# A change to a kernel

A Trainium2 kernel in Tile. Each change is traced through the code before it is run; then its result is given, and at the end why.

## The inputs

From the reference program:

~~~python
D_MODEL = 1024
BATCH = 1
SEQ = 1024
DEPTH = 1
N_MIXERS = 4
QBLOCK = 128
NORM_EPS = 1e-6
NEG_BIG = -1e30
F32 = jnp.float32
DA_HEADS = 8
DA_HEAD_DIM = 64
DA_IN_WIDTH = 3 * DA_HEADS * 2 * DA_HEAD_DIM
NSA_HEADS = 16
NSA_KV_GROUPS = 2
NSA_HEAD_DIM = 64
NSA_QBLOCK = 64
CMP_BLOCK = 32
CMP_STRIDE = 16
CMP_HIDDEN = 256
SEL_BLOCK = 64
N_SELECT = 8
WINDOW = 512
NSA_IN_WIDTH = NSA_HEADS * NSA_HEAD_DIM + 6 * NSA_KV_GROUPS * NSA_HEAD_DIM + 3 * NSA_HEADS
GDN_HEADS = 8
GDN_HEAD_DIM = 128
GDN_CHUNK = 64
GDN_IN_WIDTH = 4 * GDN_HEADS * GDN_HEAD_DIM + 2 * GDN_HEADS
CONV_WIDTH = 4
LRU_WIDTH = D_MODEL
LRU_BLOCKS = 4
LRU_C = 8.0
N_GROUPS = 4
EXPERTS_PER_GROUP = 4
N_EXPERTS = N_GROUPS * EXPERTS_PER_GROUP
TOP_K_IN_GROUP = 2
D_EXPERT = 512
kernel_name = 'hybrid_interleaved_diffattn_nsa_gdn_rglru_hmoe'
~~~

The reference program's inputs, by name, type and shape:

~~~text
x: float32 [1, 1024, 1024]
norm_mix: float32 [1, 1024]
norm_ffn: float32 [1, 1024]
da_w_in: float32 [1, 1024, 3072]
da_q_norm: float32 [1, 64]
da_k_norm: float32 [1, 64]
da_lambda_q1: float32 [1, 64]
da_lambda_k1: float32 [1, 64]
da_lambda_q2: float32 [1, 64]
da_lambda_k2: float32 [1, 64]
da_subln: float32 [1, 128]
da_w_out: float32 [1, 1024, 1024]
nsa_w_in: float32 [0, 1024, 1840]
nsa_q_norm: float32 [0, 64]
nsa_k_norm: float32 [0, 3, 64]
nsa_cmp_pos: float32 [0, 2, 32, 64]
nsa_cmp_w1: float32 [0, 2, 2048, 256]
nsa_cmp_w2: float32 [0, 2, 256, 64]
nsa_w_out: float32 [0, 1024, 1024]
gdn_w_in: float32 [0, 1024, 4112]
gdn_conv_w: float32 [0, 4, 3072]
gdn_a_log: float32 [0, 8]
gdn_dt_bias: float32 [0, 8]
gdn_out_norm: float32 [0, 128]
gdn_w_out: float32 [0, 1024, 1024]
lru_w_in: float32 [0, 1024, 2048]
lru_conv_w: float32 [0, 4, 1024]
lru_conv_b: float32 [0, 1024]
lru_w_a: float32 [0, 4, 256, 256]
lru_b_a: float32 [0, 1024]
lru_w_x: float32 [0, 4, 256, 256]
lru_b_x: float32 [0, 1024]
lru_lambda: float32 [0, 1024]
lru_w_out: float32 [0, 1024, 1024]
moe_w_group: float32 [1, 1024, 4]
moe_b_group: float32 [1, 4]
moe_w_router: float32 [1, 1024, 16]
moe_b_router: float32 [1, 16]
moe_w_gate: float32 [1, 16, 1024, 512]
moe_w_up: float32 [1, 16, 1024, 512]
moe_w_down: float32 [1, 16, 512, 1024]
~~~

## The kernel

This version passes the check below. Parts that the changes do not touch are left out, as marked.

~~~python
from contextlib import ExitStack
import concourse.bass as bass
import concourse.tile as tile
from concourse import mybir
from concourse._compat import with_exitstack
F32 = mybir.dt.float32
F32R = mybir.dt.float32r
BF = mybir.dt.bfloat16
I32 = mybir.dt.int32
AF = mybir.ActivationFunctionType
OP = mybir.AluOpType
AX = mybir.AxisListType
PSUM = bass.MemoryType.PSUM
DRAM = bass.MemoryType.DRAM
T = 1024
D = 1024
H = 8
NT = T // 128
NK = D // 128
LAMBDA_INIT = 0.2
EPS = 1e-6
NE = 16
FE = 512
CAP = 140
REM = CAP - 128
XW = D + NE
RSQRT_MAGIC = 0x5F3759DF
@with_exitstack
def trunk_layer_kernel(ctx, tc, a, out):
    nc = tc.nc
    vec, act, pool, pe, sp = nc.vector, nc.scalar, nc.gpsimd, nc.tensor, nc.sync
    ctx.enter_context(tc.manual_schedule())
    cst = ctx.enter_context(tc.tile_pool(name="cst", bufs=1))
    dram = ctx.enter_context(tc.tile_pool(name="dram", bufs=1, space=DRAM))
    def f(ap):
        return ap.bitcast(F32)
    uid = [0]
    def rsqrt(src, n, pl, tag, eng=None, bufs=2):
        eng = eng or pool
        t = pl.tile([128, 2, n], F32, name="rs_" + tag, bufs=bufs)
        y, u = t[:, 0], t[:, 1]
        eng.tensor_scalar(y.bitcast(I32), src.bitcast(I32), -0.5, float(RSQRT_MAGIC), op0=OP.mult, op1=OP.add)
        for _ in range(3):
            eng.tensor_mul(u, y, y)
            if eng is pool:
                eng.tensor_mul(u, u, src)
                eng.tensor_scalar(u, u, -0.5, 1.5, op0=OP.mult, op1=OP.add)
                eng.tensor_mul(y, y, u)
            else:
# ... lines 50 to 55 stand in the diff
                       base=0, channel_multiplier=-1)
    o_dram = dram.tile([H - 2, 128, T], F32, name="o_dram")
    xn_dram = dram.tile([T, XW], F32, name="xn_dram")
    xin = a["x"].rearrange("b (t p) d -> (b t) p d", p=128)
    w_in = a["da_w_in"].rearrange("o (c p) (s h e) -> p (o c) s h e", p=128, s=3, h=H)
    big = ctx.enter_context(tc.tile_pool(name="big", bufs=1))
    wp = ctx.enter_context(tc.tile_pool(name="wp", bufs=11))
    def big_tile(shape, dt, name, apart=False):
        return big.tile(shape, dt, name=name, tag="b8x" if apart else "b8", bufs=2 if apart else 6)
    def w_tile(shape, dt, name):
        return wp.tile(shape, dt, name=name, tag="w")
    rt = ctx.enter_context(tc.tile_pool(name="rt", bufs=1))
    wr = rt.tile([128, NK, 20], F32, name="wr")
    b20 = rt.tile([128, 20], F32, name="b20")
    gcol = rt.tile([128, NK], F32, name="gcol")
    ramp = rt.tile([128, 4], F32, name="ramp")
# ... lines 72 to 77 stand in the diff
    thr = rt.tile([128, 8], F32, name="thr")
    rank1 = rt.tile([128, NT, NE], F32, name="rank1")
    cnt1 = rt.tile([128, NE], F32, name="cnt1")
    ia = rt.tile([128, NE, 4], F32, name="ia")
    ir = rt.tile([128, 4, 4], F32, name="ir")
    gidx = rt.tile([128, NE + 4], I32, name="gidx")
    sidx = rt.tile([128, NE + 4], I32, name="sidx")
    nround = rt.tile([128, 1], I32, name="nround")
    def routing_constants():
        with nc.allow_non_contiguous_dma(reason="small vectors"):
            sp.dma_start(gcol, a["norm_ffn"].rearrange("o (c p) -> p (o c)", p=128))
            sp.dma_start(wr[:, :, 0:4], a["moe_w_group"].rearrange("o (c p) g -> p (o c) g", p=128))
            sp.dma_start(wr[:, :, 4:20], a["moe_w_router"].rearrange("o (c p) g -> p (o c) g", p=128))
            for n, lo, k in (("moe_b_group", 0, 4), ("moe_b_router", 4, 16)):
                sp.dma_start(b20[:, lo:lo + k], bass.AP(tensor=a[n].tensor, offset=a[n].offset,
                                                          ap=[[0, 128], [1, k]]))
        pool.tensor_mul(wr, wr, gcol[:, :, None].to_broadcast([128, NK, 20]))
# ... lines 95 to 100 stand in the diff
        pool.memset(ones, 1.0)
        pool.affine_select(before, ones, pattern=[[1, 128]], compare_op=OP.is_gt, fill=0.0,
                           base=0, channel_multiplier=-1)
        pool.memset(rmask, 1.0)
        pool.affine_select(rmask, rmask, pattern=[[-REM, 4]], compare_op=OP.is_ge, fill=0.0,
                           base=0, channel_multiplier=1)
        pool.affine_select(rmask, rmask, pattern=[[REM, 4]], compare_op=OP.is_ge, fill=0.0,
                           base=REM - 1, channel_multiplier=-1)
        pool.iota(tokp[:, :, 0], pattern=[[1, NT]], base=0, channel_multiplier=0, **imp)
        pool.iota(tokp[:, :, 1], pattern=[[0, NT]], base=0, channel_multiplier=1, **imp)
        pool.memset(tokp[:, :, 2:4], 1.0)
        pool.memset(cnt1, 1.0)
    order = [4 * j + b for b in range(4) for j in range(4)]
    FIRST, REST = order[:2], (range(1, 4), range(5, NE))
    def index_masks(t):
        pm = w_tile([128, NE * CAP], BF, "pm")
        def main(e):
            vec.tensor_scalar(pm[:, e * 128:e * 128 + 128], slot1[:, :128], rank1[:, t, e:e + 1], None,
                              op0=OP.is_equal)
        def rem():
            vec.tensor_tensor(pm[:, NE * 128:].rearrange("p (b j s) -> p b j s", b=4, j=4),
                              slot1[:, None, None, 128:].to_broadcast([128, 4, 4, REM]),
                              rank1[:, t].rearrange("p (j b) -> p b j", b=4)[:, :, :, None].to_broadcast([128, 4, 4, REM]),
                              op=OP.is_equal)
        return pm, [lambda e=e: main(e) for e in FIRST] + [rem] + [lambda e=e: main(e) for r in REST for e in r]
    def index_add(t, pm, ps_pool, tag, first, part=None, bufs=1):
        ps = ps_pool.tile([128, NE + 4, 4], F32, name="ix", tag=tag, bufs=bufs)
        parts = {None: [range(NE)], 0: [range(e, e + 1) for e in FIRST], 1: REST}[part]
# ... lines 129 to 131 left out
        if part != 1:
            for b in range(4):
                m = NE * 128 + b * 4 * REM
                pe.matmul(ps[:4 * REM, NE + b], lhsT=pm[:, m:m + 4 * REM], rhs=tokp[:, t], start=True, stop=True)
        if first:
            vec.tensor_copy(ia, ps[:, :NE])
            vec.tensor_copy(ir[:4 * REM], ps[:4 * REM, NE:])
            return
        for r in parts:
            es = slice(r[0], r[-1] + 1)
            vec.tensor_add(ia[:, es], ps[:, es], ia[:, es])
        if part != 1:
            vec.tensor_add(ir[:4 * REM], ps[:4 * REM, NE:], ir[:4 * REM])
    def gather_index(lo, hi):
        src, p = (ia[:, lo:hi], 128) if hi <= NE else (ir, 4 * REM)
        u = rt.tile([128, NE], F32, name="ixu", bufs=2)[:p, :hi - lo]
        vec.scalar_tensor_tensor(u, src[:p, :, 0], 128.0, src[:p, :, 1], op0=OP.mult, op1=OP.add)
        vec.tensor_copy(gidx[:p, lo:hi], u)
    def scatter_index():
        for p, lo, n, src in ((128, 0, NE, ia), (4 * REM, NE, 4, ir)):
            u = rt.tile([128, 2, NE], F32, name="ixs", bufs=2)
            tok, d = u[:p, 0, :n], u[:p, 1, :n]
            vec.scalar_tensor_tensor(tok, src[:p, :, 0], 128.0, src[:p, :, 1], op0=OP.mult, op1=OP.add)
            vec.tensor_scalar(d, src[:p, :, 2], dump[:p, 1:2], dump[:p, 0:1], op0=OP.mult, op1=OP.add)
# ... lines 156 to 158 left out
    psS = es_ps.enter_context(tc.tile_pool(name="psS", bufs=2, space=PSUM))
    psQ = es_ps.enter_context(tc.tile_pool(name="psQ", bufs=1, space=PSUM))
    att = es_att.enter_context(tc.tile_pool(name="att", bufs=1))
    bias = att.tile([128, T], F32, name="bias")
    pool.iota(bias, pattern=[[1, T]], base=-(T - 128), channel_multiplier=-1,
              allow_small_or_imprecise_dtypes=True)
    pool.affine_select(bias, bias, pattern=[[-1, T]], compare_op=OP.is_ge, fill=-1e30,
                       base=T - 128, channel_multiplier=1)
# ... lines 167 to 177 left out
    def split_w(h, c):
# ... lines 179 to 184 left out
        act.activation(wh, r, AF.Copy, scale=g)
        vec.scalar_tensor_tensor(wl, r, g, f(wh), op0=OP.mult, op1=OP.subtract)
    xt, RX = {}, {}
    def load_x(t):
        xt[t] = w_tile([128, D], F32, "xraw")
        sp.dma_start(xt[t], xin[t])
    def norm_x(tiles, eng):
        n = len(tiles)
        ss = att.tile([128, 2], F32, name="ssx", bufs=2)[:, :n]
        for i, t in enumerate(tiles):
            sq = att.tile([128, D], F32, name="sqx", tag="pdT", bufs=2)
            act.activation(sq, xt[t], AF.Square, accum_out=ss[:, i:i + 1])
        eng.tensor_scalar(ss, ss, 1.0 / D, EPS, op0=OP.mult, op1=OP.add)
        r = rsqrt(ss, n, att, f"x{n}", eng, 8)
        for i, t in enumerate(tiles):
            RX[t] = r[:, i:i + 1]
    def transpose_x(t):
        x = xt[t]
        hT[t] = big_tile([128, 2, NK, 128], F32R, "hT", t < 2)
        both = []
        if t % 2 and t < 4:
            p8 = psS.tile([128, NK, 128], F32, name="tp8", tag="sc")
        for g in range(2):
            ps = p8[:, 4 * g:4 * g + 4] if t % 2 and t < 4 else psQ.tile([128, 4, 128], F32, name="tp", bufs=2)
# ... lines 209 to 212 left out
        for ps, hh, hl in both:
            act.activation(hh, ps, AF.Copy)
        for ps, hh, hl in both:
            vec.tensor_sub(hl, ps, f(hh))
    gm8 = att.tile([NK, 128], F32, name="gm8")
    sp.dma_start(gm8, a["norm_mix"].rearrange("o (c p) -> (o c) p", p=128))
    gm = att.tile([128, NK], F32, name="gm")
# ... lines 220 to 224 left out
    for al in ALS:
        for c in range(2):
            other = slice(64 * (1 - c), 64 * (2 - c))
            vec.tensor_scalar(al[other, c], ident[other, None, :].to_broadcast([64, 2, 128]), 0.0, None, op0=OP.mult)
    QK, SS = {}, {}
    LEAD = 4
    def qkv(h, t, part):
        if part == 0:
            if h == 0 and t < LEAD and t % 2:
                qkv.ps = psQ.tile([128, 384], F32, name="qkv", tag="po", bufs=1)
            elif (8 * h + t >= LEAD and (t - LEAD) % NT in (0, 2)):
                qkv.ps = psS.tile([128, 384], F32, name="qkv", tag="sc")
            else:
                qkv.ps = psQ.tile([128, 384], F32, name="qkv", tag="qkv", bufs=1)
        ps = qkv.ps
# ... lines 240 to 243 left out
        if part == 1:
            rs = RX[t]
# ... lines 246 to 249 left out
            act.activation(qk.rearrange("p a b -> p (a b)"), ps[:, :256], AF.Copy, scale=rs)
            v = att.tile([128, 2, 128], F32R, name="vHL", bufs=13)
            vb = att.tile([128, 128], BF, name="vb", bufs=13)
            VV[h, t] = v, vb
            act.activation(v[:, 0], ps[:, 256:], AF.Copy, scale=rs)
            vec.scalar_tensor_tensor(v[:, 1], ps[:, 256:], rs, f(v[:, 0]), op0=OP.mult, op1=OP.subtract)
            sq = att.tile([128, 4, 64], F32, name="sqk")
            act.activation(sq.rearrange("p a b -> p (a b)"), qk.rearrange("p a b -> p (a b)"), AF.Square)
            vec.tensor_reduce(SS[h, t // 2][:, t % 2], sq, axis=AX.X, op=OP.add)
            act.activation(vb, f(v[:, 0]), AF.Copy)
    QN = {}
    def qk_norm(h, p):
        ss = SS.pop((h, p)).rearrange("p a b -> p (a b)")
        pool.tensor_scalar(ss, ss, 1.0 / 64, EPS, op0=OP.mult, op1=OP.add)
        rs = rsqrt(ss, 8, att, "qk").rearrange("p (a b) -> p a b", a=2)
# ... lines 265 to 267 left out
        for j in range(2):
            pool.tensor_mul(qn[:, j], qk[:, j], rs[:, j][:, :, None].to_broadcast([128, 4, 64]))
    def qk_transpose(h, p):
# ... lines 271 to 276 left out
        q, k = (psQ.tile([128, 2, 128], F32, name="tp", bufs=2) for _ in range(2))
# ... lines 278 to 283 left out
        half = slice(0, 64), slice(64, 128)
        def kmt(part, c):
            return km[part, c, 2 * p * 128:(2 * p + 2) * 128].rearrange("p (j n) -> p j n", j=2)
        for c, (a, b) in enumerate((half, half[::-1])):
            act.activation(kmt(a, c), k[a], AF.Copy)
        for c, (a, b) in enumerate((half, half[::-1])):
            act.activation(ahp[a, c], q[a], AF.Copy, scale=gq[a, 0:1])
        for c, (a, b) in enumerate((half, half[::-1])):
            vec.tensor_sub(kmt(b, c), k[a], f(kmt(a, c)))
        for c, (a, b) in enumerate((half, half[::-1])):
            vec.scalar_tensor_tensor(alp[a, c], q[a], gq[a, 0:1], f(ahp[a, c]), op0=OP.mult, op1=OP.subtract)
            act.activation(ahp[b, c], f(ahp[a, c]), AF.Copy)
    S, SC, PDT, OU, SM = {}, {}, {}, {}, {}
    def scores(h, t):
# ... lines 298 to 302 left out
        if h not in SM:
            SM[h] = att.tile([128, NT, 4], F32, name="sm", bufs=2)
        sm = SM[h][:, t]
        nm = att.tile([128, 2], F32, name="nm", bufs=2)
        tiles = []
        for c in range(2):
            if n == 2 or c == 0:
                p2 = psS.tile([128, 2, 512], F32, name="sc")
            ps = p2 if n == 2 else p2[:, c:c + 1]
            tiles.append(ps)
            for k in range(n):
                ks = slice(k * wc, (k + 1) * wc)
# ... lines 315 to 317 left out
    def biased(h, t, c):
        st, sm, nm, tiles, n, wc, w = SC[h, t]
        sv = st[c][:, :w].rearrange("p (n w) -> p n w", n=n)
        bv = bias[:, T - w:].rearrange("p (n w) -> p n w", n=n)
        vec.tensor_tensor_reduce(sv, tiles[c][:, :n, :wc], bv, -1.0, 3e38, OP.add, OP.min, nm[:, c:c + 1])
    def expo(h, t, c):
        st, sm, nm, tiles, n, wc, w = SC[h, t]
        act.activation(st[c][:, :w], st[c][:, :w], AF.Exp, scale=-1.0, bias=nm[:, c:c + 1],
                       accum_out=sm[:, c:c + 1])
    def combine(h, t):
        st, sm, nm, tiles, n, wc, w = SC.pop((h, t))
        vec.reciprocal(sm[:, 2:3], sm[:, 1:2])
        vec.scalar_tensor_tensor(sm[:, 3:4], sm[:, 0:1], nlam, sm[:, 2:3], op0=OP.mult, op1=OP.mult)
        vec.scalar_tensor_tensor(st[0][:, :w], st[1][:, :w], sm[:, 3:4], st[0][:, :w],
                                 op0=OP.mult, op1=OP.add)
    def pd_transpose(h, t):
        st = S.pop((h, t))
        ph = att.tile([128, NT, 128], F32R, name="pdH", tag="pdT", bufs=2)
        pl = att.tile([128, NT, 128], BF, name="pdL", bufs=2)
        PDT[h, t] = ph, pl
        for g in range(0, t + 1, 4):
            n = min(4, t + 1 - g)
            ps = psQ.tile([128, 4, 128], F32, name="tp", tag="po" if t < 4 else "tp", bufs=1 if t < 4 else 2)
            for k in range(n):
                pe.transpose(ps[:, k], st[:, (g + k) * 128:(g + k + 1) * 128], ident)
            act.activation(ph[:, g:g + n], ps[:, :n], AF.Copy)
            vec.tensor_sub(pl[:, g:g + n], ps[:, :n], f(ph[:, g:g + n]))
    def pv(h, t):
        if h not in OU:
            OU[h] = {}, att.tile([128, NT], F32, name="sso", bufs=2)
# ... lines 348 to 351 left out
        ps = psQ.tile([128, 2, 128], F32, name="po", bufs=1)
# ... lines 353 to 364 left out
        vec.tensor_reduce(o, ps.rearrange("p a b -> p b a"), axis=AX.X, op=OP.add)
# ... lines 366 to 368 left out
    def o_norm(h):
        ou, sso = OU[h]
        sm = SM.pop(h)
        e = att.tile([128, 2, NT], F32, name="epso")
        pool.tensor_mul(e[:, 0], sm[:, :, 0], sm[:, :, 0])
        pool.tensor_scalar(e[:, 0], e[:, 0], EPS, None, op0=OP.mult)
        pool.tensor_scalar(e[:, 1], sso, 1.0 / 128, None, op0=OP.mult)
        pool.tensor_add(e[:, 0], e[:, 0], e[:, 1])
        r = rsqrt(e[:, 0], NT, att, "o")
        for g in range(2):
            pool.tensor_mul(ou[g], ou[g], r[:, 4 * g:4 * g + 4, None].to_broadcast([128, 4, 128]))
    def o_transpose(h):
        ou, sso = OU.pop(h)
        oT = att.tile([128, T], F32, name="oT")
        for g in range(2):
            ps = psQ.tile([128, 4, 128], F32, name="tp", bufs=2)
            for k in range(4):
                pe.transpose(ps[:, k], ou[g][:, k], ident)
            act.activation(oT[:, 512 * g:512 * g + 512], ps.rearrange("p a b -> p (a b)"), AF.Copy,
                           scale=sub08)
# ... lines 389 to 391 left out
    wo, ot, xr, ORAW = {}, {}, {}, {}
    w_out = a["da_w_out"].rearrange("o (c p) d -> p (o c) d", p=128)
    o_view = o_dram.rearrange("h e t -> e h t")
    def load_gain():
        R["gain"] = w_tile([128, D], F32, "gffn")
        g = a["norm_ffn"]
        sp.dma_start(R["gain"], bass.AP(tensor=g.tensor, offset=g.offset, ap=[[0, 128], [1, D]]))
# ... lines 399 to 402 left out
    def split_wout(k):
        wo[k] = big_tile([128, 2, 2, 512], F32R, "wo", k < 2)
        r = wo.pop(("r", k))
        act.activation(wo[k][:, 0], r, AF.Copy)
        (pool if k == NK - 1 else vec).tensor_sub(wo[k][:, 1], r, f(wo[k][:, 0]))
# ... lines 408 to 410 left out
    def load_res(t):
        xr[t] = w_tile([128, D], F32, "xres")
        sp.dma_start(xr[t], xin[t])
    def prep_o(t):
# ... lines 415 to 417 left out
        for dst, src in ((slice(0, H - 2), r), (slice(H - 2, H - 1), ON[H - 2][:, None, t * 128:(t + 1) * 128])):
            act.activation(oh[:, dst], src, AF.Copy)
            vec.tensor_sub(ol[:, dst], src, f(oh[:, dst]))
        ot[t] = oh, ol
    def o_norm1(t):
# ... lines 423 to 426 left out
        pool.tensor_scalar(e[:, 0:1], e[:, 0:1], EPS, None, op0=OP.mult)
        pool.tensor_scalar(e[:, 1:2], sso[:, t:t + 1], 1.0 / 128, None, op0=OP.mult)
        pool.tensor_add(e[:, 0:1], e[:, 0:1], e[:, 1:2])
        r = rsqrt(e[:, 0:1], 1, att, "o1")
        o = ou[t // 4][:, t % 4]
        pool.tensor_scalar(o, o, r, None, op0=OP.mult)
    def o_transpose1(t):
        ou, sso = OU[H - 1]
        oh, ol = ot[t]
        ps = psQ.tile([128, 4, 128], F32, name="tp", bufs=2)
        pe.transpose(ps[:, 0], ou[t // 4][:, t % 4], ident)
        act.activation(oh[:, H - 1], ps[:, 0], AF.Copy, scale=sub08)
        vec.scalar_tensor_tensor(ol[:, H - 1], ps[:, 0], sub08, f(oh[:, H - 1]),
                                 op0=OP.mult, op1=OP.subtract)
    def out_proj(t, half, c0=0, c1=NK):
        if c0 == 0:
            if t < 4 or half == 0:
                out_proj.ps = psQ.tile([128, 512], F32, name="op", tag="qkv", bufs=1)
            else:
                out_proj.ps = psS.tile([128, 512], F32, name="op", tag="sc")
        ps = out_proj.ps
        oh, ol = ot[t]
        hs = slice(512 * half, 512 * half + 512)
        for c in range(c0, c1):
            for o, w in ((oh, 0), (oh, 1), (ol, 0)):
                pe.matmul(ps, lhsT=o[:, c], rhs=wo[4 * half + c // 2][:, w, c % 2],
                          start=(c == 0 and o is oh and w == 0), stop=(c == NK - 1 and o is ol))
        if c1 == NK:
            vec.tensor_add(xr[t][:, hs], ps, xr[t][:, hs])
    R = {}
    def square(t, half=None):
        if t not in R:
            R[t] = w_tile([128, XW], F32, "xn"), rt.tile([128, 2], F32, name="ss2", bufs=2)
        xn, ss = R[t]
        cs, k = (slice(0, D), 0) if half is None else (slice(512 * half, 512 * half + 512), half)
        junk = xn[:, cs] if half is None else R["T", t][0][:, 4:].rearrange("p a b -> p (a b)")
        act.activation(junk, xr[t][:, cs], AF.Square, accum_out=ss[:, k:k + 1])
    def residual(t):
        ot.pop(t)
        x2 = xr[t]
        sp.dma_start(out[t * 128:(t + 1) * 128], x2)
        if t == 0:
            sp.dma_start(out[T:], x2)
        square(t)
# ... lines 471 to 479 stand in the diff
                xT = att.tile([128, NK, 128], F32, name="x2T", tag="pdT", bufs=2)
            else:
                xT = w_tile([128, NK, 128], F32, "x2T")
            R["T", t] = xT, psS.tile([128, NK, 128], F32, name="tp8", tag="sc")
        xT, ps = R["T", t]
        for k in range(4 * halves[0], 4 * halves[-1] + 4):
            pe.transpose(ps[:, k], xr[t][:, k * 128:(k + 1) * 128], ident)
        for g in halves:
            act.activation(xT[:, 4 * g:4 * g + 4], ps[:, 4 * g:4 * g + 4], AF.Copy)
    def logits(t, c0=0, c1=NK):
        if c0 == 0:
            R["l", t] = psQ.tile([128, 32], F32, name="lg", tag="tp", bufs=2)
        for c in range(c0, c1):
            pe.matmul(R["l", t][:, :20], lhsT=R["T", t][0][:, c], rhs=wr[:, c], start=(c == 0), stop=(c == NK - 1))
    fill = []
    class Interleaved:
        def __getattr__(self, name):
            def call(*args, **kw):
                r = getattr(nc.vector, name)(*args, **kw)
                if fill:
                    fill.pop(0)()
                return r
            return call
    def flush():
        while fill:
            fill.pop(0)()
    def route(t):
        if t >= 0:
            logits(t)
# ... lines 509 to 577 stand in the diff
        pe.matmul(ps[:, :16], lhsT=before, rhs=sv, start=True, stop=True)
        pe.matmul(ps[:, 16:], lhsT=ones, rhs=sv, start=True, stop=True)
        r = rt.tile([128, NE], F32, name="rk1", bufs=2)
        vec.tensor_add(r, ps[:, :16], cnt1)
        vec.tensor_mul(rank1[:, t], r, sv)
        vec.tensor_add(cnt1, ps[:, 16:], cnt1)
        R["pm", t], todo = index_masks(t)
        fill.extend(todo)
    def route_i(t, part=None, tag="po"):
        index_add(t, R["pm", t], psQ, tag, t == 0, part, 2 if tag == "tp" else 1)
    def load_params():
        load_params.lqk = lqk = w_tile([128, 4, 64], F32, "lqk")
        with nc.allow_non_contiguous_dma(reason="small vectors"):
            for i, n in enumerate(("da_lambda_q1", "da_lambda_k1", "da_lambda_q2", "da_lambda_k2")):
                sp.dma_start(lqk[:, i], bass.AP(tensor=a[n].tensor, offset=a[n].offset, ap=[[0, 128], [1, 64]]))
            for i, n in enumerate(("da_q_norm", "da_k_norm")):
                for s in range(2):
                    sp.dma_start(gq[64 * s:64 * s + 64, i:i + 1], a[n].rearrange("o d -> d o"))
            sp.dma_start(sub08, a["da_subln"].rearrange("o d -> d o"))
    def lambda_and_gains():
        ld = att.tile([128, 2], F32, name="ld")
        lqk = load_params.lqk
        lj = w_tile([128, 64], F32, "lj")
        for i in range(2):
            vec.tensor_tensor_reduce(lj, lqk[:, 2 * i], lqk[:, 2 * i + 1], 1.0, 0.0, OP.mult, OP.add, ld[:, i:i + 1])
        act.activation(ld, ld, AF.Exp)
        vec.scalar_tensor_tensor(nlam, ld[:, 1:2], -LAMBDA_INIT, ld[:, 0:1], op0=OP.add, op1=OP.subtract)
        vec.scalar_tensor_tensor(gq[:, 0:1], gq[:, 0:1], 0.125, gq[:, 1:2], op0=OP.mult, op1=OP.mult)
        vec.tensor_scalar(sub08, sub08, 1.0 - LAMBDA_INIT, None, op0=OP.mult)
# ... lines 607 to 612 left out
    ps = psQ.tile([128, 4, 128], F32, name="tp", bufs=2)
    for _ in range(8):
        pe.matmul(ps[:, 1], lhsT=ident, rhs=ident, start=True, stop=True)
    pe.transpose(ps[:, 0, :NK], gm8, ident[:NK, :NK])
    vec.tensor_copy(gm, ps[:, 0, :NK])
    transpose_x(0)
    for c in range(NK):
        split_w(0, c)
    norm_x([0, 1], pool)
    def on(f_, g, *args):
        if 0 <= g < NT * H:
            f_(g // NT, g % NT, *args)
    def on1(f_, t, *args):
        if 0 <= t < NT:
            f_(t, *args)
    E0, LATE = NT * H - LEAD, 5
    def more_tokens(q):
        if q + 2 < NT:
# ... lines 631 to 633 left out
            if q + 5 < NT:
                load_x(q + 5)
    def crossings(g, h, t):
        if g % 2 and 0 <= g + 1 < NT * H:
            qk_transpose((g + 1) // NT, (g + 1) % NT // 2)
        if t == 4 and 0 < h < H - 1:
            o_transpose(h - 1)
    for g in range(-LEAD, E0 + LATE):
        h, t = divmod(g, NT)
        q = g + LEAD
        e = g - E0
        if t == 0 and 0 <= h < H:
            vec.tensor_scalar(bias, bias, 0.5, None, op0=OP.mult)
# ... lines 647 to 654 left out
        on(qkv, q, 0)
# ... lines 656 to 669 left out
        if 0 < e + NT < NT - 1:
            c = e + NT - 1
            split_wout(c)
            if c + 4 < NK:
# ... lines 674 to 692 left out
        on(qkv, q, 1)
# ... lines 694 to 696 left out
        if q % 2 and q < NT * H:
            qk_norm(q // NT, q % NT // 2)
# ... lines 699 to 713 left out
        if g == E0 - NT - 1:
            load_gain()
            for c in range(4):
                load_wout(c)
        if e == -1:
            for c in (NK - 2, NK - 1):
                split_wout(c)
            o_transpose1(0)
            load_o(1)
            load_res(0)
        on1(o_norm1, g - 1 - NT * (H - 1))
    def late(e):
        out_proj(e, 0, 0, 4)
        route_x(e - 1)
        route_i(e - 3, None, "tp")
        route_r(e - 2)
        flush()
        if e == LATE:
            prep_o(e + 1)
            o_transpose1(e + 1)
            load_o(e + 2)
        if e + 1 < NT:
            load_res(e + 1)
        out_proj(e, 0, 4, NK)
        route(e - 1)
        out_proj(e, 1)
# ... lines 740 to 745 stand in the diff
        route_r(t - 2)
        flush()
        out_proj(t, 0, 4, NK)
        start(0)
        route(t - 1)
        start(1)
        out_proj(t, 1, 0, 4)
# ... lines 753 to 763 stand in the diff
        route_x(t, (1,))
        logits(t, 4)
# ... lines 766 to 781 stand in the diff
            fill.pop(0)()
        route_i(t, 0)
        for e in FIRST:
# ... lines 785 to 797 stand in the diff
                gather_index(r[0], r[-1] + 1)
            scatter_index()
        es_ps.close()
        return other_experts
    late(LATE)
    prep_o(LATE + 2)
    o_transpose1(LATE + 2)
    es_att.close()
    wg = a["moe_w_gate"].rearrange("o e (p c) f -> p (o e) c f", p=128)
    wu = a["moe_w_up"].rearrange("o e (p c) f -> p (o e) c f", p=128)
    wd = a["moe_w_down"].rearrange("o e (c p) d -> p (o e) c d", p=128)
    def moe_round(index):
        with ExitStack() as es:
            mo = es.enter_context(tc.tile_pool(name="mo", bufs=1))
            tiles = [(0, 0), (0, 1)]
            for n in range(NE - 1):
                tiles += [(n, 2), (n, 3), (n + 1, 0), (n + 1, 1), (n, 4), (n, 5)]
            tiles[-2:-2] = [(NE - 1, 2), (NE - 1, 3)]
            tiles += [(NE - 1, 4), (NE - 1, 5)]
            LA, NR = 4, 8
            raw, full, WH, WL, X, Y, HX, XR, YR = {}, {}, {}, {}, {}, {}, {}, {}, {}
            def load(g, queue=sp):
                if g >= len(tiles):
                    return
                n, k = tiles[g]
                e = order[n]
                src = wd[:, e, :, 512 * (k - 4):512 * (k - 4) + 512] if k >= 4 else \
                    (wg, wu)[k // 2][:, e, 4 * (k % 2):4 * (k % 2) + 4]
                if g == NR - 1:
                    raw[g] = [w_tile([128, 2, 512], F32, "raw") for _ in range(2)]
                    for i, r in enumerate(raw[g]):
                        sp.dma_start(r, src[:, 2 * i:2 * i + 2])
                    return
                if (g - (g >= NR)) % (NR - 1) < 5:
                    r = mo.tile([128, 4, 512], F32, name="raw", bufs=5)
                else:
                    r = big_tile([128, 4, 512], F32, "raw", True)
                queue.dma_start(r, src)
                raw[g] = r[:, :2], r[:, 2:]
                full[g] = r
            def split_h(g):
                if g < len(tiles):
                    WH[g] = big_tile([128, 4, 512], F32R, "mH")
                    if g in full:
                        act.activation(WH[g], full[g], AF.Copy)
                        return
                    for i, r in enumerate(raw[g]):
                        act.activation(WH[g][:, 2 * i:2 * i + 2], r, AF.Copy)
            def split_l(g):
                if g < len(tiles):
                    WL[g] = mo.tile([128, 4, 512], BF, name="mL", bufs=4)
                    if g in full:
                        vec.tensor_sub(WL[g], full[g], f(WH[g]))
                        return
                    for i, r in enumerate(raw[g]):
                        vec.tensor_sub(WL[g][:, 2 * i:2 * i + 2], r, f(WH[g])[:, 2 * i:2 * i + 2])
            def gather(n):
                e = order[n]
                x = w_tile([128, XW], F32, "xg")
                pool.indirect_dma_start(out=x, out_offset=None, in_=xn_dram[:, :],
                                        in_offset=bass.IndirectOffsetOnAxis(ap=gidx[:, e:e + 1], axis=0))
                X["g", n] = x
            def gather_rem(b):
                x = w_tile([128, XW], F32, "xgr")
                pool.indirect_dma_start(out=x[:4 * REM], out_offset=None, in_=xn_dram[:, :],
                                        in_offset=bass.IndirectOffsetOnAxis(ap=gidx[:4 * REM, NE + b:NE + b + 1], axis=0))
                X["gr", b] = x
            def xpose_rem(b):
                x = X["gr", b]
                if b == 0:
                    p = ps.tile([128, NK, 4 * REM], F32, name="tp0", tag="gu", bufs=3)
                else:
                    p = ps.tile([128, NK, 4 * REM], F32, name="tp", bufs=2)
                for c in range(NK):
                    pe.transpose(p[:, c], x[:4 * REM, c * 128:(c + 1) * 128], ident[:4 * REM, :4 * REM])
                xr = mo.tile([128, NK, 4 * REM], F32, name="xr")
                act.activation(xr, p, AF.Copy)
                cr = mo.tile([128, 5], F32, name="cr", bufs=2)
                vec.tensor_tensor_reduce(cr[:4 * REM, :4], x[:4 * REM, D + b::4], rmask[:4 * REM], 1.0, 0.0,
                                         OP.mult, OP.add, cr[:4 * REM, 4:5])
                XR[b] = xr, cr
            def xpose(n):
                x = X["g", n]
                xT = mo.tile([128, NK, 2, CAP], F32R, name="xT", bufs=2)
                xb = mo.tile([128, NK, CAP], BF, name="xb", bufs=2)
# ... lines 883 to 888 left out
                def main():
                    for g in range(2):
                        gs = slice(4 * g, 4 * g + 4)
                        act.activation(xT[:, gs, 0, :128], tp[g], AF.Copy)
                        vec.tensor_sub(xT[:, gs, 1, :128], tp[g], f(xT[:, gs, 0, :128]))
                def rem():
                    b, j = divmod(n, 4)
                    r = XR[b][0][:, :, REM * j:REM * j + REM]
                    act.activation(xT[:, :, 0, 128:], r, AF.Copy)
                    vec.tensor_sub(xT[:, :, 1, 128:], r, f(xT[:, :, 0, 128:]))
                    vec.tensor_copy(xb, f(xT[:, :, 0]))
                    X["T", n] = xT, xb
# ... lines 901 to 922 left out
            def results():
                return [ps.tile([128, 2, 512], F32, name="gu", bufs=3) for _ in range(2)]
# ... lines 925 to 927 left out
            def prepare(g):
# ... lines 929 to 934 left out
                while done_l[0] <= g + lead:
                    split_l(done_l[0])
                    load(done_l[0] + NR)
# ... lines 938 to 948 left out
            def gate(n, behind=None):
                def silu():
                    GT[n] = []
                    for p in sums(res):
                        gt = mo.tile([128, 2, CAP], F32, name="gt", bufs=2)
                        vec.tensor_reduce(gt, p, axis=AX.X, op=OP.add)
                        act.activation(gt, gt, AF.Silu)
                        GT[n].append(gt)
                xT, xb = X["T", n]
                res = results()
                half(res, xT, xb, 0, NK, behind)
                half(res, xT, xb, 4, NK, silu)
            def up(n, first, second):
                def hidden():
                    if b:
                        b()
                    HX[n] = hx, hb = w_tile([128, 4, 2, CAP], F32R, "hx"), mo.tile([128, 4, CAP], BF, name="hb", bufs=2)
                    for i, p in enumerate(sums(res)):
                        ut = mo.tile([128, 2, CAP], F32, name="ut", bufs=2)
                        qs = slice(2 * i, 2 * i + 2)
                        vec.tensor_reduce(ut, p, axis=AX.X, op=OP.add)
                        vec.tensor_mul(ut, GT[n][i], ut)
                        act.activation(hx[:, qs, 0], ut, AF.Copy)
                        act.activation(hb[:, qs], f(hx[:, qs, 0]), AF.Copy)
                        vec.tensor_sub(hx[:, qs, 1], ut, f(hx[:, qs, 0]))
                xT, xb = X["T", n]
                res = results()
                a_ = first() if first else ()
                half(res, xT, xb, 0, NK, lambda: [do() for do in a_])
                b = second() if second else None
                half(res, xT, xb, 4, NK, hidden)
            def down(n, q, first=None):
                def out_():
                    if a_:
                        a_()
                    for i, p in enumerate(sums(res)):
                        yl = mo.tile([128, 2, CAP], F32, name="yl", tag="ut", bufs=2)
                        act.activation(yl, p[:, :, :, 1], AF.Copy)
                        vec.tensor_add(Y[n][:, 4 * q + 2 * i:4 * q + 2 * i + 2], p[:, :, :, 0], yl)
                if q == 0:
                    Y[n] = w_tile([128, NK, CAP], F32, "yT")
# ... lines 990 to 992 left out
            def finish(n):
                b, j = divmod(n, 4)
                y = Y.pop(n)
                if j == 0:
                    YR[b] = mo.tile([128, NK, 4, REM], F32, name="yr", bufs=2)
                act.activation(YR[b][:, :, j], y[:, :, 128:], AF.Copy)
                return add(lambda c: y[:, c, :128], 128, order[n], X["g", n][:, D + order[n]:D + order[n] + 1])
            def finish_rem(b):
                yr = YR.pop(b)
                return add(lambda c: yr[:, c].rearrange("p a b -> p (a b)"), 4 * REM, NE + b, XR[b][1][:4 * REM, 4:5])
            def add(part, m, col, cw):
# ... lines 1004 to 1008 left out
                def rest():
                    yo = w_tile([128, D], F32, "yo")
                    for g in range(2):
                        act.activation(yo[:m, 512 * g:512 * g + 512], tp[g][:m].rearrange("p a b -> p (a b)"), AF.Copy,
                                       scale=cw)
                    pool.indirect_dma_start(out=out[:, :], out_offset=bass.IndirectOffsetOnAxis(ap=sidx[:m, col:col + 1], axis=0),
                                            in_=yo[:m], in_offset=None, compute_op=OP.add)
                return rest
            def start(part):
                if part == 0:
                    split_h(0)
                    for g in range(5, NR):
                        load(g)
                elif part == 1:
                    pass
                elif part == 2:
                    split_l(0)
                elif part == 3:
                    split_h(1)
                elif part == 4:
                    load(0 + NR)
                elif part == 5:
                    for g in range(2, 5):
                        split_h(g)
                else:
                    gather(0)
                    gather_rem(0)
                    gather(1)
# ... lines 1037 to 1053 stand in the diff
                if n in (5, 9, NE - 2):
                    finish_rem((n - 1) // 4 - 1)()
                if n % 4 == 2 and n + 2 < NE:
                    xpose_rem(n // 4 + 1)
            gate(0, lambda: rest(ps) if rest else None)
            for n in range(NE - 1):
                if n + 2 < NE:
                    gather(n + 2)
                    if n % 4 == 1 and n + 3 < NE:
                        gather_rem((n + 3) // 4)
                up(n, lambda: xpose(n + 1), (lambda: finish(n - 1)) if n else None)
                gate(n + 1)
                if n == NE - 2:
                    up(NE - 1, None, None)
                down(n, 0)
                after(n)
                down(n, 1)
            n = NE - 1
            down(n, 0, lambda: finish(n - 1))
            down(n, 1)
            finish(n)()
            finish_rem(n // 4)()
    def general_rounds():
        mx = rt.tile([128, 10], F32, name="mx")
        vec.tensor_reduce(mx[:, 0:1], cnt1, axis=AX.X, op=OP.max)
        vec.tensor_scalar(mx[:, 1:9], thr, 1.0, mx[:, 0:1], op0=OP.add, op1=OP.is_lt)
        vec.tensor_reduce(mx[:, 9:10], mx[:, 1:9], axis=AX.X, op=OP.add)
        vec.tensor_copy(nround, mx[:, 9:10])
        n = nc.values_load(nround[0:1, 0:1], min_val=0, max_val=8)
        with tc.For_i(0, n):
            vec.tensor_scalar(rank1, rank1, -float(CAP), None, op0=OP.add)
            moe_round(next_index)
    def next_index(start):
        with tc.tile_pool(name="psi", bufs=1, space=PSUM) as psi:
            for t in range(NT):
# ... lines 1089 to 1092 left out
        gather_index(0, NE)
        gather_index(NE, NE + 4)
# ... lines 1095 to 1097 left out
    def first_index(start):
        for e in range(LATE + 1, NT - 1):
# ... lines 1100 to 1106 left out
def kernel(**inputs):
# ... lines 1108 to 1116 left out
    out = nc.dram_tensor("out_0_dram", (T + 128, D), F32, kind="ExternalOutput").ap()
# ... lines 1118 to 1120 left out
    return r.results[0]["out_0_dram"][:T].reshape(1, T, D)
~~~

## The check

Each version is built for the chip and then run in the instruction-level simulator with its race detector on. The run must end, and the outputs must be finite and agree with the reference within bounds. A version can fail by a data race, a semaphore race, a deadlock, NaN or inf, wrong values, a read of memory that it has not written, or a refusal by the build. The simulator fills memory that was never written with NaN and refuses most reads of bytes that still belong to an earlier tile. Tile gives a tile its slot at its first write; tiles of one tag take their slots in the order in which the code first writes them, while other ready work may be reordered; a deadlock over slots is found when the kernel is built.

## Change 1, to the kernel above

~~~diff
--- before.py
+++ after.py
@@ -50,6 +50,15 @@
                 eng.scalar_tensor_tensor(u, u, -0.5, src, op0=OP.mult, op1=OP.mult)
                 eng.scalar_tensor_tensor(y, u, 1.5, y, op0=OP.add, op1=OP.mult)
         return y
+    def rsqrt_half(h):
+        t = rt.tile([128, 2], F32, name="rs_h")
+        y, u = t[:, 0:1], t[:, 1:2]
+        vec.tensor_scalar(y.bitcast(I32), h.bitcast(I32), -0.5, float(RSQRT_MAGIC - (1 << 22) - (1 << 30)),
+                          op0=OP.mult, op1=OP.add)
+        for _ in range(3):
+            vec.scalar_tensor_tensor(u, y, h, y, op0=OP.mult, op1=OP.mult)
+            vec.scalar_tensor_tensor(y, u, 1.5, y, op0=OP.add, op1=OP.mult)
+        return y
     ident = cst.tile([128, 128], F32, name="ident")
     pool.memset(ident, 0.0)
     pool.affine_select(ident, ident, pattern=[[1, 128]], compare_op=OP.not_equal, fill=1.0,
@@ -72,6 +81,7 @@
     before = rt.tile([128, 128], BF, name="before")
     ones = rt.tile([128, 128], BF, name="ones")
     slot1 = rt.tile([128, CAP], BF, name="slot1")
+    iota16 = rt.tile([128, NE], F32, name="iota16")
     tokp = rt.tile([128, NT, 4], BF, name="tokp")
     dump = rt.tile([128, 2], F32, name="dump")
     rmask = rt.tile([128, 4], F32, name="rmask")
@@ -95,6 +105,7 @@
         imp = dict(allow_small_or_imprecise_dtypes=True)
         pool.iota(ramp, pattern=[[-1, 4]], base=4, channel_multiplier=0, **imp)
         pool.iota(thr, pattern=[[CAP, 8]], base=CAP, channel_multiplier=0, **imp)
+        pool.iota(iota16, pattern=[[1, NE]], base=0, channel_multiplier=0, **imp)
         pool.iota(slot1, pattern=[[1, CAP]], base=1, channel_multiplier=0, **imp)
         pool.iota(dump[:, 0:1], pattern=[[0, 1]], base=T, channel_multiplier=1, **imp)
         pool.iota(dump[:, 1:2], pattern=[[0, 1]], base=-T, channel_multiplier=-1, **imp)
@@ -471,9 +482,13 @@
         xn, ss = R[t]
         pool.tensor_scalar(ss[:, 0:1], ss[:, 0:1], 1.0 / D, EPS, op0=OP.mult, op1=OP.add)
         R[t] = xn, rsqrt(ss[:, 0:1], 1, rt, "x2")
-    def times_gain(t, x, q):
-        pool.tensor_mul(R[t][0][:, :D].rearrange("p (c q) -> p c q", q=128)[:, :, q], x[:, :, q],
-                        R["gain"].rearrange("p (q c) -> p c q", c=NK)[:, :, q])
+    def times_gain(t, x, q, scale=None):
+        dst = R[t][0][:, :D].rearrange("p (c q) -> p q c", q=128)[:, q]
+        src, gain = (y.rearrange("p (q c) -> p q c", c=NK)[:, q] for y in (x, R["gain"]))
+        if scale is None:
+            vec.tensor_mul(dst, src, gain)
+        else:
+            vec.scalar_tensor_tensor(dst, src, scale, gain, op0=OP.mult, op1=OP.mult)
     def route_x(t, halves=(0, 1)):
         if 0 in halves:
             if t < 5:
@@ -509,69 +524,54 @@
             route_b(t)
         flush()
     iv = Interleaved()
-    def first_of(eq, name):
+    def others_of(eq, name):
         w = rt.tile([128, 5], F32, name=name, bufs=2)
         iv.tensor_tensor_reduce(w[:, :4], eq, ramp, 1.0, 0.0, OP.mult, OP.max, w[:, 4:5])
-        iv.tensor_scalar(w[:, :4], w[:, :4], w[:, 4:5], None, op0=OP.is_equal)
+        iv.tensor_scalar(w[:, :4], w[:, :4], w[:, 4:5], -1e30, op0=OP.not_equal, op1=OP.mult)
         return w[:, :4]
-    def route_b(t, between=None):
+    def route_b(t):
         xn, rs = R[t]
         x2, ps = xr.pop(t), R.pop(("l", t))
         R.pop(("T", t))
         lg = rt.tile([128, 20], F32, name="lg", bufs=2)
         iv.scalar_tensor_tensor(lg, ps[:, :20], rs, b20, op0=OP.mult, op1=OP.add)
-        if t < NT - 1:
-            act.activation(xn[:, :D].rearrange("p (c q) -> p q c", q=128), x2.rearrange("p (q c) -> p q c", c=NK),
-                           AF.Copy, scale=rs)
-            times_gain(t, xn[:, :D].rearrange("p (c q) -> p c q", q=128), slice(0, 128))
-        else:
+        if t == NT - 1:
             act.activation(xn[:, :D], xn[:, :D], AF.Copy, scale=rs)
             sp.dma_start(xn_dram[t * 128:(t + 1) * 128, :D], xn[:, :D])
-            between()
-        l16 = lg[:, 4:].rearrange("p (g e) -> p g e", g=4)
         s = rt.tile([128, 8], F32, name="rs", bufs=2)
         e4 = rt.tile([128, 4], F32, name="e4", bufs=2)
         eq = rt.tile([128, 4], F32, name="eq", bufs=2)
-        m = rt.tile([128, 4, 4], F32, name="mx4", bufs=2)
-        k = rt.tile([128, 4, 4, 4], F32, name="k16", bufs=2)
-        o1, o2, l2, c = (k[:, i] for i in range(4))
-        sel = rt.tile([128, 4, 4], BF, name="sel", bufs=2)
-        rampb = ramp[:, None, :].to_broadcast([128, 4, 4])
-        def wide(x):
-            return x[:, :, None].to_broadcast([128, 4, 4])
+        lm = rt.tile([128, 4, 4], F32, name="lm", bufs=2)
+        m8 = rt.tile([128, 8], F32, name="m8", bufs=2)
+        i8 = rt.tile([128, 8], mybir.dt.uint32, name="i8", bufs=2)
+        i2 = rt.tile([128, 2], F32, name="i2", bufs=2)
+        k = rt.tile([128, 2, NE], F32, name="k16", bufs=2)
+        o1, c2 = k[:, 0], k[:, 1]
+        sel = rt.tile([128, NE], BF, name="sel", bufs=2)
         iv.tensor_reduce(s[:, 0:1], lg[:, :4], axis=AX.X, op=OP.max, negate=True)
-        iv.tensor_reduce(m[:, 0], l16, axis=AX.X, op=OP.max)
         act.activation(e4, lg[:, :4], AF.Exp, bias=s[:, 0:1], accum_out=s[:, 1:2])
         iv.tensor_scalar(eq, lg[:, :4], s[:, 0:1], 0.0, op0=OP.add, op1=OP.is_equal)
-        iv.tensor_tensor(o1, l16, wide(m[:, 0]), op=OP.is_equal)
-        og = first_of(eq, "og")
-        iv.tensor_mul(o1, o1, rampb)
-        iv.tensor_reduce(m[:, 1], o1, axis=AX.X, op=OP.max)
-        iv.tensor_tensor(o1, o1, wide(m[:, 1]), op=OP.is_equal)
-        iv.scalar_tensor_tensor(l2, o1, -1e30, l16, op0=OP.mult, op1=OP.add)
-        iv.tensor_reduce(m[:, 2], l2, axis=AX.X, op=OP.max)
-        iv.tensor_tensor(o2, l2, wide(m[:, 2]), op=OP.is_equal)
-        iv.tensor_sub(m[:, 3], m[:, 2], m[:, 0])
-        iv.tensor_mul(o2, o2, rampb)
-        iv.tensor_tensor_reduce(e4, og, m[:, 3], 1.0, 0.0, OP.mult, OP.add, s[:, 3:4])
-        iv.tensor_reduce(m[:, 1], o2, axis=AX.X, op=OP.max)
-        act.activation(s[:, 4:5], s[:, 3:4], AF.Exp)
-        iv.reciprocal(s[:, 2:3], s[:, 1:2])
-        iv.tensor_tensor(o2, o2, wide(m[:, 1]), op=OP.is_equal)
-        iv.tensor_scalar(s[:, 5:6], s[:, 4:5], 1.0, None, op0=OP.add)
-        iv.tensor_add(c, o1, o2)
+        out_g = others_of(eq, "og")
+        iv.tensor_tensor(lm, lg[:, 4:].rearrange("p (g e) -> p g e", g=4),
+                         out_g[:, :, None].to_broadcast([128, 4, 4]), op=OP.add)
+        lm = lm.rearrange("p g e -> p (g e)")
+        iv.max(m8, lm)
+        iv.max_index(i8, m8, lm)
+        act.activation(s[:, 4:5], m8[:, 0:1], AF.Exp, scale=-1.0, bias=m8[:, 1:2])
+        iv.tensor_copy(i2, i8[:, :2])
+        iv.tensor_scalar(o1, iota16, i2[:, 0:1], None, op0=OP.is_equal)
+        iv.scalar_tensor_tensor(sel, iota16, i2[:, 1:2], o1, op0=OP.is_equal, op1=OP.add)
+        iv.scalar_tensor_tensor(s[:, 5:6], s[:, 4:5], 1.0, s[:, 1:2], op0=OP.add, op1=OP.mult)
         iv.reciprocal(s[:, 5:6], s[:, 5:6])
-        iv.tensor_mul(sel, c, wide(og))
-        iv.tensor_mul(s[:, 5:6], s[:, 5:6], s[:, 2:3])
         iv.tensor_mul(s[:, 6:7], s[:, 5:6], s[:, 4:5])
-        iv.tensor_scalar(c, o1, s[:, 5:6], None, op0=OP.mult)
-        iv.scalar_tensor_tensor(c, o2, s[:, 6:7], c, op0=OP.mult, op1=OP.add)
-        iv.tensor_mul(xn[:, D:].rearrange("p (g e) -> p g e", g=4), c, wide(og))
+        iv.tensor_scalar(c2, iota16, i2[:, 1:2], s[:, 6:7], op0=OP.is_equal, op1=OP.mult)
+        iv.scalar_tensor_tensor(xn[:, D:], o1, s[:, 5:6], c2, op0=OP.mult, op1=OP.add)
         if t < NT - 1:
+            times_gain(t, x2, slice(0, 128), rs)
             sp.dma_start(xn_dram[t * 128:(t + 1) * 128], xn)
         else:
             sp.dma_start(xn_dram[t * 128:(t + 1) * 128, D:], xn[:, D:])
-        R[t] = sel.rearrange("p g e -> p (g e)")
+        R[t] = sel
     def route_r(t):
         sv = R.pop(t)
         ps = psQ.tile([128, 32], F32, name="rk", tag="tp", bufs=2)
@@ -740,6 +740,10 @@
         residual(e)
     def last(start):
         t = NT - 1
+        def warm_up(n):
+            warm = psQ.tile([128, 512], F32, name="warm", tag="qkv", bufs=1)
+            for _ in range(n):
+                pe.matmul(warm, lhsT=before, rhs=ones[:, None, :].to_broadcast([128, 4, 128]), start=True, stop=True)
         out_proj(t, 0, 0, 4)
         route_x(t - 1)
         route_i(t - 3)
@@ -753,11 +757,10 @@
         route_x(t, (0,))
         square(t, 0)
         xn, ss = R[t]
-        pool.tensor_scalar(ss[:, 0:1], ss[:, 0:1], 1.0 / D, EPS, op0=OP.mult, op1=OP.add)
-        x2 = xr[t].rearrange("p (q c) -> p c q", c=NK)
+        pool.tensor_scalar(ss[:, 0:1], ss[:, 0:1], -0.5 / D, -0.5 * EPS, op0=OP.mult, op1=OP.add)
+        x2 = xr[t]
         times_gain(t, x2, slice(0, 64))
         route_i(t - 2)
-        start(2)
         out_proj(t, 1, 4, NK)
         square(t, 1)
         logits(t, 0, 4)
@@ -766,16 +769,17 @@
         ot.pop(t)
         x_sum = xr[t]
         times_gain(t, x2, slice(64, 128))
-        vec.scalar_tensor_tensor(ss[:, 1:2], ss[:, 1:2], 1.0 / D, ss[:, 0:1], op0=OP.mult, op1=OP.add)
-        R[t] = xn, rsqrt(ss[:, 1:2], 1, rt, "x2", vec)
+        vec.scalar_tensor_tensor(ss[:, 1:2], ss[:, 1:2], -0.5 / D, ss[:, 0:1], op0=OP.mult, op1=OP.add)
+        R[t] = xn, rsqrt_half(ss[:, 1:2])
         start(3)
         route_r(t - 1)
         rest = fill[3:]
         del fill[3:]
-        route_b(t, lambda: start(4))
+        route_b(t)
         sp.dma_start(out[t * 128:(t + 1) * 128], x_sum)
         start(5)
         flush()
+        warm_up(14)
         route_i(t - 1, 0)
         route_r(t)
         for _ in range(3):
@@ -785,13 +789,14 @@
             gather_index(e, e + 1)
         gather_index(NE, NE + 4)
         start(6)
-        warm = psS.tile([128, 512], F32, name="warm", tag="sc")
-        for _ in range(9):
-            pe.matmul(warm, lhsT=before, rhs=ones[:, None, :].to_broadcast([128, 4, 128]), start=True, stop=True)
+        start(2)
+        start(4)
+        warm_up(12)
         for do in rest:
             do()
         route_i(t - 1, 1)
         flush()
+        warm_up(8)
         def other_experts(ps_pool):
             index_add(t, R["pm", t], ps_pool, "gu", False, 1, 3)
             for r in REST:
@@ -1037,17 +1042,15 @@
             for g in range(5):
                 load(g)
             rest = index(start)
-            split_l(1)
             ps = es.enter_context(tc.tile_pool(name="psm", bufs=1, space=PSUM))
             main, rem = xpose(0)
             main()
-            load(1 + NR, act)
             xpose_rem(0)
             warm = ps.tile([128, 128], F32, name="warm", tag="gu", bufs=3)
             for _ in range(12):
                 pe.matmul(warm, lhsT=before, rhs=ones, start=True, stop=True)
             rem()
-            for g in (2, 3):
+            for g in (1, 2, 3):
                 split_l(g)
                 load(g + NR)
             def after(n):
~~~

### Trace

1. Inventory, in diff order.
 - `rsqrt_half`: new Vector routine, `rt` tile `rs_h` [128,2].
 - `iota16` [128,16] F32 in `rt`, with a Pool `iota` in `routing_constants`.
 - `times_gain`: Pool to Vector, new views, optional scale.
 - `first_of` becomes `others_of`; `route_b` is rewritten around `max`/`max_index` with tiles `lm`, `m8`, `i8`, `i2` and a smaller `k16`; `between` goes.
 - `last`: `warm_up` on `psQ` tag `qkv`; the mean square takes factor -0.5; `start(2)` and `start(4)` move after `start(6)`; the `sc` warm tile goes.
 - `moe_round`: `split_l(1)` and `load(9)` move into the final loop, and `load(9)` leaves the ACT queue for SP.

2. `rsqrt_half`: does the integer seed survive a negative input? The producers are `-0.5 / D, -0.5 * EPS` on half 0, then `ss[:, 1:2] * (-0.5/D) + ss[:, 0:1]`, so h = -x/2 with x the mean square plus EPS. As int32, h is -2^31 + bits(x) - 2^23. Times -0.5 this is 2^30 - bits(x)/2 + 2^22. Adding `RSQRT_MAGIC - (1 << 22) - (1 << 30)` leaves MAGIC - bits(x)/2, the usual seed. For x = 1: 1597463007 - 532676608 = 1064786399, a float just below 1. The fp32 rounding of numbers near 2^30 costs around a hundred units, negligible for a seed. Each trip gives u = y·h·y = -xy²/2 and y = (u+1.5)·y, which is Newton's step, three times. `h` is a [128,1] F32 scalar; `y` and `u` are written before they are read. The values are right.

3. `times_gain` addressing: D index q*8+c goes to xn index c*128+q. The new `dst` is `"p (c q) -> p q c"`, and source and gain are `"p (q c) -> p q c"`, each sliced on q. Element (q=5,c=2): source 42, gain 42, destination 261; the old views gave the same. For t=7 the two calls cover q 0..63 and 64..127 without scale, and ACT then multiplies `xn[:, :D]` by `rs`. For t<7 one call computes x2·rs·gain. `square(t)` used xn as junk earlier; Tile tracks that write-after-write. Shapes are [128,64,8] or [128,128,8], all SBUF from partition 0.

4. Does the later Vector read of `x2` for t<7 cause a slot cycle on tag `w`? The last read of `xr[t]` moves from the head to the tail of `route_b(t)`. A cycle could come from a `w` tile first written between those points. `pm` is first written by closures in `fill`, popped inside `iv` calls. In `late`, `route_r(e - 2)` is followed by `flush()` before `route(e - 1)`; in `last`, `route_r(t - 2)` and `flush()` likewise precede `route(t - 1)`. So `fill` is empty there, for the calls of `route` in `late` and `last`. For t=7, `fill` holds three closures writing `pm`, but in that branch x2's readers are already traced: both `times_gain` calls, with `out[...]` reading `x_sum` after, as it did. The `rs_x2` tile (two slots) is read until the end of `route_b(t)`, while the next is made in `residual` after `route(e - 1)`. No cycle shows.

5. `others_of`: `eq*ramp` with ramp 4,3,2,1; the maximum lands in `w[:, 4:5]`. `not_equal` then `* -1e30` gives 0 for the first winning group and -1e30 for the others. With eq = (0,1,1,0): products 0,3,2,0, maximum 3, output (-1e30, 0, -1e30, -1e30). The addition broadcasts per group, so `lm` holds four logits and twelve values at about -1e30, all finite.

6. `iv.max(m8, lm)` takes the top eight of 16 columns; slots 0 and 1 are real logits because the group has four. `max_index` writes uint32 `i8`; the Trainium skill's Vector page describes MATCH_VALUE_LOAD plus FIND_INDEX_8 as an instruction pair with one input each, and both inputs here are in SBUF. Could the repeated -1e30 entries disturb the result? After `max_index`, only `i8[:, :2]` and `m8[:, 0:2]` are read. An exact tie of the two leading logits is an input matter, and nothing printed makes one.

7. Weights. `Exp(-m8[0] + m8[1])` is e^(l2-l1). Then s5 = 1/((1+e)·s1) and s6 = s5·e. The old code had 1/(1+e) times 1/s1, and times e: equal. `i2` converts indices 0..15 to F32, exact. `o1` is one-hot of the first; `sel` is one-hot of the second plus `o1`, values 0 or 1, exact in BF16. `c2` is the second one-hot times s6, its two pointer scalars both F32; `xn[:, D:]` = o1·s5 + c2. Expert index g*4+e is the flat order of `lg[:, 4:]`, matching the former `sel` rearrangement. `iota16` is written by Pool in `routing_constants`, beside the other constants.

8. Fewer `iv` calls drain fewer closures: `route` ends with `flush()`. In `last`, `rest = fill[3:]` leaves three, and more than three `iv` calls follow in `route_b(t)`; after the `flush()` there, `route_r(t)` adds 2+1+14=17 and three are popped. The list cannot be empty at that pop.

9. PSUM for `warm_up`: [128,512] F32 is 2048 bytes, one bank, tag `qkv` with one slot. The prior holder is `out_proj(t, 0)`, whose `tensor_add` reader is traced before. `out_proj(t, 1)` for t=7 uses `sc`. Three warm tiles succeed each other, all written by TensorE only, each with `start=True`, nobody reading. No other open group shares that bank, since the tag owns it. Operands `before` and `ones` exist. All calls precede `es_ps.close()`.

10. The moved expert loads. mo `raw` has five slots: g=0..4, then g=8 since (8-1)%7=0. `load(8)` needs slot 0 free: readers `split_h(0)` in `start(0)` and `split_l(0)` in `start(2)`, both traced before `start(4)`. `load(9)`, `load(10)`, `load(11)` each follow their `split_l`. `mL` has four slots for g=0..3, filled in order. Does the SP wait for `split_l(0)` block something it needs? Loads 0..7 and the xn stores are traced earlier on SP; WH[0] is ACT work. No back edge. `next_index` is partly left out, including its order of `start` calls; no printed line shows a bad one.

11. Space in `rt`: out go `k16` 512 and `mx4` 128 bytes; in come 64+128+64+64+16+8+256=600. No growth before padding. New names `lm`, `m8`, `i8`, `i2`, `rs_h` meet no printed namesake in `rt`.

12. Weighing: no fault was followed to a failure. The riskiest new access is the late Vector read of `x2` across `w` slots and `fill`; in `late` and `last` it is closed by `flush()` before `route(...)`. Next is the index path through `max_index`, closed by reading only the two leading entries. The forecast is a pass, with residual doubt over the left-out lines.

Verdict before the run: it passes the check (chance of passing: 85 in 100).

### Result

The version passed the check. It also gave the right result on a Trainium2 chip.

## Why change 1 passed

A near version deadlocked:

~~~text
DeadlockException: Deadlock detected!
Tile raw_8747 (needed by I-8748, InstDMACopy from kernel.py::840) is waiting for a slot of tag 'raw' (without tag= or offset=, a tile's tag is its name) of pool 'mo' (bufs=5); all of that tag's slots are held by raw_8133, raw_8135, raw_8137, raw_8139, raw_8657.
If the tiles on a line above must be live at the same time, raise bufs= for their tag or give some of them another tag.
  line 1123, in kernel: with tile.TileContext(nc) as tc:
~~~

From that version to this one:

~~~diff
--- before.py
+++ after.py
@@ -1046,5 +1046,4 @@
             main, rem = xpose(0)
             main()
-            load(1 + NR, act)
             xpose_rem(0)
             warm = ps.tile([128, 128], F32, name="warm", tag="gu", bufs=3)
@@ -1052,6 +1051,5 @@
                 pe.matmul(warm, lhsT=before, rhs=ones, start=True, stop=True)
             rem()
-            split_l(1)
-            for g in (2, 3):
+            for g in (1, 2, 3):
                 split_l(g)
                 load(g + NR)
~~~

The place most easily broken is the refill of `raw` tiles in pool `mo`, tag `raw`, with `bufs=5`. Loads 0 to 4 fill it; `load(8)`, since (8-1)%7 = 0, takes the slot of tile 0, and `load(1 + NR)`, since (9-1)%7 = 1, is also a `raw` tile and needs tile 1's slot. That slot frees only after `split_h(1)` in `start(3)` and `split_l(1)`, the last reader of tile 1.

In this version `for g in (1, 2, 3):` writes `split_l(g)` before `load(g + NR)`, so each refill follows its reader.

The near version kept `load(1 + NR, act)` after `main()` but moved `split_l(1)` after `rem()`. Its message shows a `raw` tile waiting while five others hold the tag: four names two apart and the later raw_8657, likely tiles 1 to 4 and tile 8. The message does not name the later reader. Likely the cycle runs so: the load on the ACT queue waits for `split_l(1)`; the ACT copies of `xpose_rem(0)` and `rem()` stand behind that load; `rem()`'s Vector subtraction needs an ACT copy, and `split_l(1)` stands behind it on Vector.

The rule comes from the code's slot count and the message. The kernel before the change had `split_l(1)` ahead of that load.

The trace in hindsight. Step 10 decided it: "`load(9)`, `load(10)`, `load(11)` each follow their `split_l`" closes the `raw` refill, the very place the near version broke. Recounted: seed 1597463007 - 532676608 = 1064786399; destination 2*128+5 = 261; closures 2+1+14 = 17; space 600 bytes in against 512+128 = 640 out. Step 12 ranked the `x2` read as riskiest and left the refill unmentioned, though step 10 had closed it. Step 10 leans on left-out lines of `next_index`; step 6 leaves a tie to the inputs. The result settles both for the inputs run, and the chip run confirms `max_index` and the negative seed there; other inputs were not run, and nothing printed shows whether a tie was among those that were.

To carry over. When a change moves the last reader of a rotating tile or the load that refills its slot, count the tag's `bufs` and check that the reader of the tile being replaced is still written before the load, and what stands behind that load on its queue.
